# A change to a kernel

A Trainium2 kernel in raw Bass for eight cores. Each change is traced through the code before it is run; then its result is given, and at the end why.

## The inputs

From the reference program:

~~~python
D_MODEL = 1024
BATCH = 1
SEQ = 1024
DEPTH = 1
CHUNK = 64
N_META = 16
N_HEADS = 8
HEAD_DIM = 64
V_HEAD_DIM = 2 * HEAD_DIM
QK_COLS = N_HEADS * 2 * HEAD_DIM
ATTN_WIDTH = N_HEADS * V_HEAD_DIM
ROPE_DIMS = HEAD_DIM // 4
ROPE_THETA = 500000.0
Q_BLOCK = 128
NEG_INF = -1e30
CONV_WIDTH = D_MODEL
CONV_K = 31
SPLIT_IDX = [QK_COLS, 2 * QK_COLS, 2 * QK_COLS + ATTN_WIDTH,
             2 * QK_COLS + ATTN_WIDTH + 2 * CONV_WIDTH]
IN_COLS = 2 * QK_COLS + ATTN_WIDTH + 2 * CONV_WIDTH + 2 * D_MODEL
PEER_HEADS = 8
PEER_KEYS = 128
PEER_N = PEER_KEYS * PEER_KEYS
PEER_DKEY = 256
PEER_TOPK = 16
PEER_TOKEN_BLOCK = 128
LN_EPS = 1e-5
DEEPNORM_ALPHA = (2 * DEPTH) ** 0.25
DEEPNORM_BETA = (8 * DEPTH) ** -0.25
kernel_name = "hybrid_diffattn_conformer_peer_block"
~~~

The reference program's inputs, by name, type and shape, before any split over the cores:

~~~text
x: float32 [1, 1024, 1024]
meta: float32 [16, 1024]
ln_in_g: float32 [1024]
ln_in_b: float32 [1024]
w_in: float32 [1, 1024, 7168]
b_in: float32 [1, 7168]
lambda_q1: float32 [1, 64]
lambda_k1: float32 [1, 64]
lambda_q2: float32 [1, 64]
lambda_k2: float32 [1, 64]
subln_g: float32 [1, 128]
w_attn_proj: float32 [1, 1024, 1024]
dw_kernel: float32 [1, 31, 1024]
dw_bias: float32 [1, 1024]
conv_ln_g: float32 [1, 1024]
conv_ln_b: float32 [1, 1024]
w_conv_proj: float32 [1, 1024, 1024]
b_conv_proj: float32 [1, 1024]
w_out: float32 [1, 1024, 1024]
b_out: float32 [1, 1024]
ln1_g: float32 [1, 1024]
ln1_b: float32 [1, 1024]
peer_wq: float32 [1, 1024, 2048]
peer_subkeys: float32 [1, 8, 2, 128, 128]
peer_u: float32 [1, 16384, 1024]
peer_v: float32 [1, 16384, 1024]
ln2_g: float32 [1, 1024]
ln2_b: float32 [1, 1024]
~~~

## The kernel

This version passes the check below. Parts that the changes do not touch are left out, as marked.

~~~python
import math
import concourse.bass as bass
from concourse import mybir
F32 = mybir.dt.float32
F32R = mybir.dt.float32r
U32 = mybir.dt.uint32
ACT = mybir.ActivationFunctionType
ALU = mybir.AluOpType
AX = mybir.AxisListType
CORES = 8
P = 128
D = 1024
KD = D // P
T = 1024
M = 16
L = T + M
# ... lines 17 to 20 left out
TAPS = 31
PAD = TAPS - 1
K = 16
KEYS = 128
HALF = 4
TILES = T // P + 1
BANK = 512
# ... lines 28 to 33 left out
OWN = PAD
META = PAD + T
COLS = PAD + L
C_QKV = 0
C_GLU = C_QKV + 12
C_QKV2 = C_GLU + 16
C_FILL = C_QKV2 + 12
# ... lines 41 to 80 left out
class Chain:
    def __init__(self, eng, sem):
        self.eng, self.sem, self.n = eng, sem, 0
    def mark(self, ins):
        ins.then_inc(self.sem, 1)
        self.n += 1
        return self.n
    def then(self, ins):
        self.eng.wait_ge(self.sem, self.mark(ins))
def row(ap, n=P):
    return ap.rearrange("(o d) -> o d", o=1).to_broadcast([n, ap.shape[0]])
def tile_cols(t):
    if t == TILES - 1:
        return META, M
    return OWN + t * P, P
def encoder_block(nc, A, out):
    def sem(name):
        return nc.alloc_semaphore(name=name)
    base = 16512
    def place(name, shape, at, dt=F32):
        return nc.alloc_sbuf_tensor_at(name, shape, dt, offset=base + at)
    KB = 1024
    identity = place("identity", [P, P], 0)
# ... lines 104 to 106 left out
    KT = X + 2 * HT
    VA = KT + HALF * L * 4
# ... lines 109 to 111 left out
    v_sb = place("v_sb", [P, TILES, BANK], VA)
    W = VA + TILES * BANK * 4
    h_own = place("h_own", [P, D], W)
    UP = W + 4 * KB
    u_pad = place("u_pad", [P, KD, PAD + P], UP)
    YC = UP + KD * (PAD + P) * 4
    y_conv = place("y_conv", [P, KD, P], YC)
    MK = YC + 4 * KB
    kmask = place("kmask", [P, L], MK, F32R)
    PR = MK + L * 4
    prob = place("prob", [P, 2, L], PR)
    slot_at = [512 + 4 * KB * j for j in range(16)] + [TAIL + 4 * KB, TAIL + 8 * KB, VA, VA + 4 * KB, VA + 14 * KB, PR + 4 * KB]
    raw_slot = [place(f"raw{j}", [P, D], x) for j, x in enumerate(slot_at)]
    part_slot = [place(f"part{j}", [P, D], x, F32R) for j, x in enumerate(slot_at)]
    ring = Ring()
    WT = PR + 2 * L * 4
    wT = place("wT", [P, TILES, P], WT)
    QT = WT + TILES * P * 4
# ... lines 130 to 136 stand in the diff
    k_tok = place("k_tok", [P, 2, BANK], PR)
    rot = place("rot", [P, 4, 8, ROT], PR + 4 * KB)
    glu_t = place("glu_t", [P, 2, PAD + P], YC)
    glu_a = place("glu_a", [P, 2, PAD + P], YC + 1280)
    glu_parts = place("glu_parts", [P, 2, PAD + P], YC + 2560)
    prod = [place("prod0", [P, 4, P], PR + 5 * KB), place("prod1", [P, 4, P], QT + 4 * KB)]
    mask_raw = place("mask_raw", [P, L], QT + 2 * KB)
    qk_bias = place("qk_bias", [P, D], WT)
    def beside(name, r):
        return place(name, [P, BANK], (X + r * COLS * 4 + 640 + 31) // 32 * 32)
# ... lines 147 to 150 left out
    oT_hi = place("oT_hi", [P, 4, P], VA + 8 * KB, F32R)
    oT_lo = place("oT_lo", [P, 4, P], VA + 10 * KB, F32R)
    oT_late = place("oT_late", [P, 4, P], VA + 12 * KB)
    y_tok = place("y_tok", [P, D], UP)
    z = place("z", [P, KD, P], YC)
    o_sq = place("o_sq", [P, 2, HALF, P], YC)
    ln1_g, ln1_b, out_bias = ([beside(f"{x}{f}", 2 * i + f) for f in range(2)]
                              for i, x in enumerate(("ln1_g", "ln1_b", "out_bias")))
    merged = place("merged", [P, D], KT)
# ... lines 160 to 162 left out
    res = place("res", [P, D], KT + 12 * KB)
# ... lines 164 to 166 left out
    h1 = place("h1", [P, D], TAIL)
# ... lines 168 to 175 left out
    ln2_g = place("ln2_g", [P, D], X)
    ln2_b = place("ln2_b", [P, D], X + 4 * KB)
    final = place("final", [P, D], X + 8 * KB)
    sub = place("sub", [P, 2 * HEADS, KEYS], MK)
    q_tok = place("q_tok", [P, 2, BANK], G + 8 * KB)
# ... lines 181 to 207 left out
    hmask = small("hmask", [P, PAD])
# ... lines 209 to 217 left out
    mv = small("mv", [P, 2, 2])
# ... lines 219 to 223 left out
    iota = small("iota", [P, KEYS])
    eps = small("eps", [P, 1])
    ln_sum = small("ln_sum", [P, 2, 3])
# ... lines 227 to 236 stand in the diff
    halved, mask_made, lam_sum, lam_exp = sem("halved"), sem("mask_made"), sem("lam_sum"), sem("lam_exp")
    glu_copied, glu_sum, glu_ev, u_done, u_masked = sem("glu_copied"), sem("glu_sum"), sem("glu_ev"), sem("u_done"), sem("u_masked")
    tap_done, conv_done = sem("tap_done"), sem("conv_done")
    pj, qk_ev, qk_rope, tk, tk_ev, v_ev = (sem(x) for x in ("pj", "qk_ev", "qk_rope", "tk", "tk_ev", "v_ev"))
    at_s, at_mx, at_ex, at_rr, at_mix = (sem("at_" + x) for x in ("s", "mx", "ex", "rr", "mix"))
    at_rest = sem("at_rest")
    at_tr, at_wt, at_o, at_oev = (sem("at_" + x) for x in ("tr", "wt", "o", "oev"))
    y_tr, y_ev, y_var, y_std, y_hat = (sem("y_" + x) for x in ("tr", "ev", "var", "std", "hat"))
    z_tr, z_s, z_hi, z_lo = (sem("z_" + x) for x in ("tr", "s", "hi", "lo"))
    tgb_in, cdb_in, ga_ev, ga_th = (sem(x) for x in ("tgb_in", "cdb_in", "ga_ev", "ga_th"))
    o_small, o_var, o_std, o_norm = (sem("o_" + x) for x in ("small", "var", "std", "norm"))
    o_biased = sem("o_biased")
    o_tr, o_hi, o_lo = (sem("o_" + x) for x in ("tr", "hi", "lo"))
    m_done, m_tr, m_hi, m_lo, m_late = (sem("m_" + x) for x in ("done", "tr", "hi", "lo", "late"))
    o_late = sem("o_late")
    ln1_in, r_var, r_std, h1_done = (sem(x) for x in ("ln1_in", "r_var", "r_std", "h1_done"))
    h_tr, h_hi, h_lo, h_all = (sem("h_" + x) for x in ("tr", "hi", "lo", "all"))
    sub_in = sem("sub_in")
    qy_ev, qy_tr, qy_tev, qy_s, qy_sev = (sem("qy_" + x) for x in ("ev", "tr", "tev", "s", "sev"))
    cv_found, cv_exp, picked, p_tr, p_ev = (sem(x) for x in ("cv_found", "cv_exp", "picked", "p_tr", "p_ev"))
    ge, g_mm, g_ev = (sem(x) for x in ("ge", "g_mm", "g_ev"))
    hot_dve, hot_act, hot_bare = (sem(x) for x in ("hot_dve", "hot_act", "hot_bare"))
    vt, cf_done, ch, cl = sem("vt"), sem("cf_done"), sem("ch"), sem("cl")
    ln2_in, f_first, f_var, f_std = (sem(x) for x in ("ln2_in", "f_first", "f_var", "f_std"))
    f_done, f_out = sem("f_done"), sem("f_out")
    ATTN_ORDER = (2, 3, 0, 1, 6, 7, 4, 5)
    OUT_ORDER = (0, 1, 4, 5, 2, 3, 6, 7)
    def chunk_source(i):
        if C_ATTN <= i < C_OUT:
# ... lines 266 to 271 stand in the diff
    def hi(i):
        return part_slot[ring.hi[i]][:, :]
    def lo(i):
# ... lines 275 to 278 left out
    S = [five[:, 0:L], five[:, 5 * BANK - L:5 * BANK]]
    REST = L - 2 * BANK
    KEY_RUNS = [[(0, BANK), (BANK, BANK), (2 * BANK, REST)], [(REST, BANK), (REST + BANK, BANK), (0, REST)]]
# ... lines 282 to 284 left out
    FILL = 7
    def fill_bank(g):
        return FILL if g < len(FILL_GROUPS) - 1 else 4
# ... lines 288 to 293 stand in the diff
        return [(0, PAD, 0), (PAD, M, META)]
    def ln_bank(f):
        return 6 + f
# ... lines 297 to 302 left out
    def taps_until(u):
        return 4 * u if u <= TILES else 4 * TILES + 5 * (u - TILES)
    def qkv_first(half):
# ... lines 306 to 328 stand in the diff
                    sp.wait_ge(at_o, HEADS)
# ... lines 330 to 337 stand in the diff
            for f in range(2):
                w = slice(f * BANK, f * BANK + BANK)
                sp.wait_ge(f_done, f + 1)
                sp.dma_start(out[:, w], final[:, w]).then_inc(f_out, 16)
            sp.wait_ge(f_out, 32)
        @block.gpsimd
# ... lines 344 to 357 stand in the diff
                             (lamv[:, 0, :], row(A["lambda_q1"])), (lamv[:, 1, :], row(A["lambda_k1"])),
                             (lamv[:, 2, :], row(A["lambda_q2"])), (lamv[:, 3, :], row(A["lambda_k2"])),
                             (sub_g[:, 0:1], A["subln_col"]), (iota[:, :], A["iota"])):
                pool.dma_start(dst, src).then_inc(param_in, 16)
            pool.wait_ge(at_o, HALF)
            pool.dma_start(qk_bias[:, :], row(A["qk_bias"][1])).then_inc(qkb_in, 16)
            pool.wait_ge(used, C_FILL)
            def bias_rows(dst, name, halves, count):
                for g, half_row in zip(halves, dst):
                    pool.dma_start(half_row[:, :], row(A[name][g * BANK:g * BANK + BANK])).then_inc(count, 16)
            bias_rows(tg, "gate_bias", range(4), tgb_in)
            for dst, name, count in ((cd, "b_conv_proj", cdb_in), (v_bias, "v_bias", vb_in), (out_bias, "b_out", ln1_in),
                                     (ln1_g, "ln1_g", ln1_in), (ln1_b, "ln1_b", ln1_in)):
                bias_rows(dst, name, range(2), count)
            pool.wait_ge(used, C_OUT + 6)
            pool.dma_start(sub[:, :, :], A["subkeys"]).then_inc(sub_in, 16)
        @block.tensor
        def _(pe):
            def three(dst, w_hi, w_lo, x_hi, x_lo, first, last):
                nc.tensor.matmul(dst, w_hi, x_hi, start=first, stop=False)
                nc.tensor.matmul(dst, w_hi, x_lo, start=False, stop=False)
                return nc.tensor.matmul(dst, w_lo, x_hi, start=False, stop=last)
            def project(dst, x_hi, x_lo, first_chunk, quarters=range(4), halves=None):
                for q in quarters:
# ... lines 382 to 385 left out
                    for e in range(2):
                        k = 2 * q + e
                        w = slice(e * BANK, e * BANK + BANK)
                        ins = three(dst, x_hi[:, k, :], x_lo[:, k, :], hi(c)[:, w], lo(c)[:, w], k == 0, k == KD - 1)
                    ins.then_inc(used, 1)
            def whole(dst, xs, c, first, last):
                pe.wait_ge(raw_in[ring.raw[c]], ring.landed[c])
                for e in range(2):
                    ins = nc.tensor.matmul(dst, xs[e], raw(c)[:, e * BANK:e * BANK + BANK], start=first and e == 0,
                                           stop=last and e == 1)
                ins.then_inc(used, 1)
            def turn_half(src, f, banks, done, count):
                pe.wait_ge(done, f + 1)
                for k in range(4):
                    ins = nc.tensor.transpose(PS[:, banks[f], k * P:k * P + P],
                                              src[:, (4 * f + k) * P:(4 * f + k + 1) * P], identity[:, :])
                ins.then_inc(count, 1)
            def turn(src, banks, count):
                for f in range(2):
                    for k in range(4):
                        ins = nc.tensor.transpose(PS[:, banks[f], k * P:k * P + P],
                                                  src[:, (4 * f + k) * P:(4 * f + k + 1) * P], identity[:, :])
                    ins.then_inc(count, 1)
            def turn_ln(j):
                n = LN_ROWS[j]
                src = h_own[:, :] if j == 0 else xn[:, j % 2, :]
                pe.wait_ge(ln_xn, j + 1)
                if j:
                    pe.wait_ge(ln_lo, 2 * j)
                for f in range(2):
                    for k in range(4):
# ... lines 417 to 423 stand in the diff
                    pe.wait_ge(glu_copied, x)
                c = C_GLU + x
                pe.wait_ge(lo_made, ring.made[c])
# ... lines 427 to 436 left out
            def branch_piece(x):
# ... lines 438 to 441 left out
                elif g and q == 0:
# ... lines 443 to 445 left out
                project(PS[:, fill_bank(g), :], zT_hi if conv else own_hi, zT_lo if conv else own_lo, C_FILL + 4 * g,
                        [q])
            def qkv_unit(half, u):
# ... lines 449 to 461 stand in the diff
                        k = 2 * q + e
                        w = slice(e * BANK, e * BANK + BANK)
                        ins = three(PS[0:n, bank, :], hT_hi[:, k, c0:c0 + n], hT_lo[:, k, c0:c0 + n],
                                    hi(c)[:, w], lo(c)[:, w], k == 0, k == KD - 1)
                    if one:
                        ins.then_inc(used, 1)
                if not one:
                    ins.then_inc(pj, 1)
            def turn_qk(half, u):
# ... lines 471 to 474 left out
                for h in range(HALF):
                    ins = nc.tensor.transpose(PS[:, 4 + u % 2, h * P:h * P + n], k_tok[0:n, u % 2, h * P:h * P + P],
                                              identity[0:n, 0:n])
# ... lines 478 to 500 left out
            def turn_weights(half, h, runs):
# ... lines 502 to 506 left out
                for b in runs:
# ... lines 508 to 510 left out
                    for j in range(j0, j0 + count):
                        n = P if j < TILES - 1 else M
                        bank, at = W_AT[j]
                        ins = nc.tensor.transpose(PS[0:n, bank, at:at + P], prob[:, 1, j * P:j * P + n],
                                                  identity[:, :])
                    ins.then_inc(at_tr, 1)
            def sum_values(half, h):
                g = half * HALF + h
                for j in range(TILES):
                    if j == 0:
                        pe.wait_ge(at_wt, 3 * g + 2)
                    elif j == W_RUNS[2][0]:
                        pe.wait_ge(at_wt, 3 * g + 3)
                    n = P if j < TILES - 1 else M
                    ins = nc.tensor.matmul(PS[:, 6, 0:P], wT[0:n, j, :], v_sb[0:n, j, h * P:h * P + P],
                                           start=(j == 0), stop=(j == TILES - 1))
# ... lines 527 to 542 stand in the diff
                        pe.wait_ge(at_oev, HALF)
                        pe.wait_ge(glu_copied, 2 * KD)
                        turn(y_conv[:, :, :].rearrange("p k t -> p (k t)"), (6, 7), y_tr)
# ... lines 546 to 549 left out
                if half == 0:
                    pe.wait_ge(ln_lo, 2 * TILES)
# ... lines 552 to 577 left out
            for f in range(2):
# ... lines 579 to 581 left out
                for k in range(HALF):
                    ins = nc.tensor.transpose(PS[:, 6 + f, k * P:k * P + P], o_all[:, f * HALF + k, :], identity[:, :])
                ins.then_inc(o_tr, 1)
            def early(dst, x_hi, x_lo, first_chunk, first, last):
                for e in range(2):
                    c = first_chunk + e
                    pe.wait_ge(lo_made, ring.made[c])
                    for y in range(2):
                        k, w = 2 * e + y, slice(y * BANK, y * BANK + BANK)
                        ins = three(dst, x_hi[:, k, :], x_lo[:, k, :], hi(c)[:, w], lo(c)[:, w], first and k == 0,
                                    last and k == 3)
                    ins.then_inc(used, 1)
            def late(dst, x, first_chunk, first, last):
                for e in range(2):
                    whole(dst, [x[:, 2 * e + y, :] for y in range(2)], first_chunk + e, first and e == 0, last and e == 1)
# ... lines 597 to 613 left out
            def turn_query(g):
# ... lines 615 to 617 left out
                for j in range(4):
                    ins = nc.tensor.transpose(PS[:, 2 + g % 2, j * P:j * P + P], q_tok[:, g % 2, j * P:j * P + P],
                                              identity[:, :])
# ... lines 621 to 646 left out
            def turn_act(b):
# ... lines 648 to 652 left out
                for j in range(4):
                    ins = nc.tensor.transpose(PS[:, 2 + b % 2, j * P:j * P + P],
                                              act_tab[:, (4 * b + j) * P:(4 * b + j + 1) * P], identity[:, :])
                ins.then_inc(vt, 1)
            pe.wait_ge(h_all, 1)
            for i in range(C_V - C_U):
# ... lines 659 to 668 left out
                elif i == 1:
                    score_query(3)
                elif i == PICKS:
                    pe.wait_ge(picked, 1)
                    for j in range(3):
                        ins = nc.tensor.transpose(PS[:, 2, j * P:j * P + P],
                                                  pick[:, j, :, :].rearrange("p h k -> p (h k)"), identity[:, :])
                    ins.then_inc(p_tr, 1)
                elif i >= COEFS and i - COEFS in (0, 2):
# ... lines 678 to 680 left out
            def second(i, f):
# ... lines 682 to 684 left out
                w = slice(f * BANK, f * BANK + BANK)
# ... lines 686 to 700 left out
        def _(act):
            made = 0
            def high(upto):
                nonlocal made
                for i in range(made, min(upto, CHUNKS)):
                    if i in WHOLE:
                        continue
                    act.wait_ge(raw_in[ring.raw[i]], ring.landed[i])
                    if ring.parts_before[i] is not None:
                        act.wait_ge(used, ring.parts_before[i] + 1)
                    nc.scalar.activation(hi(i), raw(i), ACT.Copy).then_inc(hi_made, 1)
                made = max(made, min(upto, CHUNKS))
# ... lines 713 to 725 stand in the diff
                act.wait_ge(ln_var, j + 1)
                n, u = LN_ROWS[j], j % 2
                nc.scalar.activation(std[0:n, u, 1:2], std[0:n, u, 0:1], ACT.Sqrt).then_inc(ln_std, 1)
            def high_ln(j):
                for f in range(2):
                    act.wait_ge(ln_tr, 2 * j + f + 1)
                    for r0, n, c0 in ln_cols(j):
                        ins = nc.scalar.activation(hT_hi[:, 4 * f:4 * f + 4, c0:c0 + n],
                                                   half_tiles(ln_bank(f), f)[:, :, r0:r0 + n], ACT.Copy)
                    ins.then_inc(ln_hi, 1)
            def high_turned(dst, banks, turned, count, scale=1.0, halves=range(2)):
                for f in halves:
                    act.wait_ge(turned, f + 1)
                    nc.scalar.activation(dst[:, 4 * f:4 * f + 4, :], half_tiles(banks[f], f), ACT.Copy,
# ... lines 740 to 745 left out
            def tap_products(upto):
                nonlocal taken
                for x in range(taken, min(upto, 2 * TAPS)):
# ... lines 749 to 753 left out
                    for y in range(4):
                        j = 4 * q + y
                        src = u_pad[:, j, k:k + P]
                        if k == 0:
                            ins = nc.scalar.activation(y_conv[:, j, :], src, ACT.Identity, bias=chan[:, 2, j:j + 1],
                                                       scale=taps[:, j, 0:1])
                        else:
                            ins = nc.scalar.activation(prod[q][:, y, :], src, ACT.Copy, scale=taps[:, j, k:k + 1])
# ... lines 762 to 764 left out
            high(1)
            high_ln(0)
            high(2)
            root(1)
            high(4)
            act.wait_ge(eps_set, 1)
            ln_moments(2)
            def qk_copy(half, u):
# ... lines 773 to 779 stand in the diff
            def v_copy(half, u):
                t = unit_tile(u)
                _, n = tile_cols(t)
                qkv_done(act, half, u)
                nc.scalar.activation(v_sb[0:n, t, :], PS[0:n, u % 4, :], ACT.Copy).then_inc(v_ev, 1)
            def exp_map(half, h, m):
# ... lines 786 to 793 left out
                nc.scalar.activation(prob[:, m, :], S[m], ACT.Exp, bias=negmax[:, m:m + 1],
                                     accum_out=sums[:, g % 2, m:m + 1]).then_inc(at_ex, 1)
            def weights_copy(g, runs):
                for b in runs:
# ... lines 798 to 803 left out
                    if b == 2:
                        bank, at = W_AT[TILES - 1]
                        ins = nc.scalar.activation(wT[0:M, TILES - 1, :], PS[0:M, bank, at:at + P], ACT.Copy)
# ... lines 807 to 812 left out
            def squares(f):
                act.wait_ge(o_biased, f + 1)
                nc.scalar.activation(o_sq[:, 1, :, :], o_all[:, f * HALF:f * HALF + HALF, :], ACT.Square,
                                     scale=2.0 ** -70).then_inc(o_small, 1)
            for half in range(2):
                first = qkv_first(half)
                fill = C_FILL if half else C_GLU
                if half:
# ... lines 821 to 832 stand in the diff
                        high(fill + 2)
                    if 1 <= u <= 10:
                        qk_copy(half, u - 1)
                    if half == 1 and u == 2 * TILES:
                        for f in range(2):
                            act.wait_ge(y_tr, f + 1)
                            nc.scalar.activation(y_tok[:, f * BANK:f * BANK + BANK], PS[:, 6 + f, :],
# ... lines 840 to 844 left out
                    elif u == TILES + 2:
                        act.wait_ge(mask_in, 32)
# ... lines 847 to 855 left out
                high(fill + 4)
                exp_map(half, 0, 0)
                exp_map(half, 0, 1)
                if half:
                    for f in range(2):
                        act.wait_ge(z_tr, f + 1)
                        for k in range(4 * f, 4 * f + 4):
                            ins = nc.scalar.activation(z[:, k, :], PS[:, 5 + f, (k % 4) * P:(k % 4 + 1) * P], ACT.Silu,
                                                       bias=chan[:, 4, k:k + 1], scale=chan[:, 3, k:k + 1])
                        ins.then_inc(z_s, 1)
                for h in range(HALF):
# ... lines 867 to 869 left out
                    high(fill + 4 * h + AHEAD[half] + 6)
# ... lines 871 to 877 left out
                    high(fill + 4 * h + AHEAD[half] + 8)
                    if half == 0:
                        glu_out(2 * h + 1)
                    elif h == 0:
# ... lines 882 to 886 left out
                    elif h == 1:
# ... lines 888 to 892 left out
            high(C_FILL + 22)
            squares(1)
            high(C_ATTN)
            act.wait_ge(o_var, 1)
            nc.scalar.activation(o_ms[:, 1, :], o_ms[:, 1, :], ACT.Sqrt).then_inc(o_std, 1)
            high(C_ATTN + 2)
            high(C_ATTN + 3)
# ... lines 900 to 902 left out
            high(C_ATTN + 4)
            gate_out(len(FILL_GROUPS) - 1)
            high(C_OUT + 1)
            high_turned(mT_hi, (2, 3), m_tr, m_hi, 0.5, [0])
            high(C_OUT + 4)
            act.wait_ge(m_tr, 2)
            nc.scalar.activation(mT_late[:, :, :], half_tiles(3, 1), ACT.Copy, scale=0.5).then_inc(m_late, 1)
            high(C_QUERY + 2)
# ... lines 911 to 926 left out
            for g in range(4):
                high(C_QUERY + 4 * g + 8)
# ... lines 929 to 954 left out
            for i in range(C_V - C_U):
                n, q = divmod(i, 4)
                high(C_U + i + 5)
                if q == 3:
                    act.wait_ge(used, C_U + i + 1)
                    nc.scalar.activation(act_tab[:, n * BANK:n * BANK + BANK], PS[:, 6 + n % 2, :],
# ... lines 961 to 964 left out
                elif i == 1:
                    score_copy(3)
                elif i == SEARCH + 24:
                    act.wait_ge(cv_found, 1)
                    nc.scalar.activation(pick[:, 2, :, :], pick[:, 2, :, :], ACT.Exp).then_inc(cv_exp, 1)
                elif i == PICKS:
# ... lines 971 to 973 left out
                elif i in (COEFS + 2, COEFS + 5):
# ... lines 975 to 979 left out
            for i in range(KEYS):
                high(C_V + i + 5)
# ... lines 982 to 986 left out
        def _(dve):
            c = Chain(dve, chain)
            made = 0
            def low(upto):
                nonlocal made
                for i in range(made, min(upto, CHUNKS)):
                    if i in WHOLE:
                        continue
                    dve.wait_ge(hi_made, ring.made[i])
                    nc.vector.tensor_tensor(lo(i), raw(i), hi(i).bitcast(F32),
                                            ALU.subtract).then_inc(lo_made, 1)
                made = max(made, min(upto, CHUNKS))
            def moments(x, n, u, count):
                nc.vector.bn_stats(stats[0:n, 0, :], x[0:n, 0:BANK])
                c.then(nc.vector.bn_stats(stats[0:n, 1, :], x[0:n, BANK:D]))
                variance(n, u, count)
            def variance(n, u, count):
                c.then(nc.vector.bn_aggr(mv[0:n, u, :], stats[0:n, :, :].rearrange("p a b -> p (a b)")))
                nc.vector.tensor_scalar(std[0:n, u, 0:1], mv[0:n, u, 1:2], LN_EPS, None, ALU.add).then_inc(count, 1)
            def norm(j):
# ... lines 1007 to 1022 stand in the diff
            def low_ln(j):
                for f in range(2):
                    dve.wait_ge(ln_hi, 2 * j + f + 1)
                    for r0, n, c0 in ln_cols(j):
                        ins = nc.vector.tensor_tensor(hT_lo[:, 4 * f:4 * f + 4, c0:c0 + n],
                                                      half_tiles(ln_bank(f), f)[:, :, r0:r0 + n],
                                                      hT_hi[:, 4 * f:4 * f + 4, c0:c0 + n].bitcast(F32), ALU.subtract)
                    ins.then_inc(ln_lo, 1)
            def low_turned(dst, high_part, banks, high_made, count, scale, halves=range(2)):
                for f in halves:
                    k = slice(4 * f, 4 * f + 4)
                    dve.wait_ge(high_made, f + 1)
                    nc.vector.scalar_tensor_tensor(dst[:, k, :], half_tiles(banks[f], f), scale,
                                                   high_part[:, k, :].bitcast(F32), ALU.mult,
                                                   ALU.subtract).then_inc(count, 1)
            def glu_add(x):
# ... lines 1039 to 1042 left out
                dst = (glu_a if value else glu_t)[:, j % 2, :]
                if x:
                    dve.wait_ge(glu_sum, x)
                nc.vector.tensor_copy(glu_parts[:, :, :], PS[:, FILL, 0:2 * (PAD + P)]
                                      .rearrange("p (s t) -> p s t", s=2)).then_inc(glu_copied, 1)
                dve.wait_ge(glu_copied, x + 1)
                nc.vector.scalar_tensor_tensor(dst, glu_parts[:, 0, :], chan[:, 1 - value, j:j + 1],
# ... lines 1050 to 1074 left out
            norm(0)
            low(1)
            low_ln(0)
            low(2)
            norm(1)
            low(4)
            def qk_out(half, u):
                t = unit_tile(u)
                _, n = tile_cols(t)
                done = half * 10 + u
# ... lines 1085 to 1091 stand in the diff
                dve.wait_ge(qk_rope, done)
                xm = x.rearrange("p (x d) -> p x d", d=HD)
                r1, r2 = xm[:, :, 0:ROT], xm[:, :, ROT:2 * ROT]
                cs, sn = (y[0:n, t, :].unsqueeze(1).to_broadcast([n, 8, ROT]) for y in (cos_t, sin_t))
                for j, (a, b) in enumerate(((r1, cs), (r2, sn), (r2, cs), (r1, sn))):
                    ins = nc.vector.tensor_tensor(rot[0:n, j, :, :], a, b, ALU.mult)
                c.then(ins)
                nc.vector.tensor_tensor(r1, rot[0:n, 0, :, :], rot[0:n, 1, :, :], ALU.subtract)
# ... lines 1100 to 1116 left out
            def branch_add(x):
                kind, g = FILL_GROUPS[x]
                dst = tg[g] if kind == "gate" else cd[g]
# ... lines 1120 to 1122 left out
                nc.vector.tensor_tensor(dst[:, :], PS[:, fill_bank(x), :], dst[:, :], ALU.add).then_inc(ga_ev, 1)
# ... lines 1124 to 1136 left out
            for half in range(2):
                first = qkv_first(half)
                fill = C_FILL if half else C_GLU
                if half == 1:
                    dve.wait_ge(u_done, KD)
                    nc.vector.tensor_tensor(u_pad[:, :, 0:PAD], u_pad[:, :, 0:PAD],
                                            hmask[:, :].unsqueeze(1).to_broadcast([P, KD, PAD]),
# ... lines 1144 to 1159 stand in the diff
                        low(fill + 2)
                    if u <= TILES:
                        qk_out(half, u)
                    if half:
                        add_taps(taps_until(u))
                    if half == 1 and u == 2 * TILES:
                        dve.wait_ge(y_ev, 2)
                        moments(y_tok, P, 0, y_var)
                        dve.wait_ge(y_std, 1)
                        c.then(nc.vector.reciprocal(std[:, 0, 1:2], std[:, 0, 1:2]))
                        nc.vector.tensor_scalar(y_tok[:, :], y_tok[:, :], mv[:, 0, 0:1], std[:, 0, 1:2], ALU.subtract,
                                                ALU.mult).then_inc(y_hat, 1)
                if half == 0:
                    dve.wait_ge(param_in, 9 * 16)
# ... lines 1174 to 1178 left out
                    c.then(nc.vector.tensor_tensor(lam[:, 2:3], lam[:, 0:1], lam[:, 1:2], ALU.subtract))
# ... lines 1180 to 1185 left out
                low(fill + 3)
                if half == 0:
                    glu_add(1)
                low(fill + 4)
                mix(half, 0)
                for h in range(HALF):
                    low(fill + 4 * h + AHEAD[half] + 4)
                    if h + 1 < HALF:
                        maxima(half, h + 1)
                    if half == 0:
                        glu_add(4 * h + 2)
                        low(fill + 4 * h + 7)
                        glu_add(4 * h + 3)
                        glu_mix(2 * h)
                    else:
                        branch_add(h)
                        low(fill + 4 * h + AHEAD[half] + 6)
                    if half == 1 and h == 0:
                        for f in range(2):
                            k = slice(4 * f, 4 * f + 4)
                            dve.wait_ge(z_hi, f + 1)
                            nc.vector.tensor_tensor(zT_lo[:, k, :], z[:, k, :], zT_hi[:, k, :].bitcast(F32),
                                                    ALU.subtract).then_inc(z_lo, 1)
                    if half == 1 and h == 1:
                        mean_squares(0)
                    if half == 1 and h == 2:
                        dve.wait_ge(ln1_in, 96)
                        for f in range(2):
                            w = slice(f * BANK, f * BANK + BANK)
                            nc.vector.scalar_tensor_tensor(h_own[:, w], h_own[:, w], ALPHA, out_bias[f][:, :], ALU.mult,
                                                           ALU.add).then_inc(halved, 1)
                    if h + 1 < HALF:
                        mix(half, h + 1)
                        if half == 0:
                            glu_add(4 * h + 4)
                            low(fill + 4 * h + 8)
# ... lines 1222 to 1224 left out
            low(C_FILL + 22)
            mean_squares(1)
            low(C_FILL + 23)
# ... lines 1228 to 1237 left out
            low(C_ATTN)
# ... lines 1239 to 1248 left out
            low(C_ATTN + 3)
            low_turned(oT_lo, oT_hi, (6, 7), o_hi, o_lo, sub_g[:, 1:2], [0])
            low(C_ATTN + 7)
# ... lines 1252 to 1255 left out
            for f in range(2):
                w = slice(f * BANK, f * BANK + BANK)
# ... lines 1258 to 1304 left out
            def search(x):
# ... lines 1306 to 1327 left out
                elif x == 21:
                    nc.vector.tensor_tensor(pick[:, 2, :, :], cv[:, :, :], cv[:, :, 0:1].to_broadcast([P, HEADS, K]),
                                            ALU.subtract).then_inc(cv_found, 1)
# ... lines 1331 to 1373 left out
            def low_coef(b):
                dve.wait_ge(ch, b + 1)
                nc.vector.tensor_tensor(c_lo[:, b % 2, :, :], gate_tab[:, 4 * b:4 * b + 4, :],
                                        c_hi[:, b % 2, :, :].bitcast(F32), ALU.subtract).then_inc(cl, 1)
# ... lines 1378 to 1437 left out
    for half in range(2):
# ... lines 1439 to 1472 left out
    for core in range(CORES):
        order = [core] + [x for x in range(CORES) if x != core]
        flat = frames.reshape(T, D)
        before = flat[core * P - PAD:core * P] if core else np.concatenate([meta[:PAD - M], meta])
# ... lines 1477 to 1504 left out
~~~

## The check

Each version is built for the chip and then run in the instruction-level simulator with its race detector on. The run must end, and the outputs must be finite and agree with the reference within bounds. A version can fail by a data race, a semaphore race, a deadlock, NaN or inf, wrong values, a read of memory that it has not written, or a refusal by the build. The simulator fills memory that was never written with NaN and refuses most reads of bytes that still belong to an earlier tile.

## Change 1, to the kernel above

~~~diff
--- before.py
+++ after.py
@@ -130,7 +130,7 @@
     qT = place("qT", [P, HALF, P], QT)
     o_all = place("o_all", [P, HEADS, P], QT + 2 * KB)
     SM = QT + 6 * KB + 64
-    xin = place("xin", [P, 2, D], VA)
+    xin = [place(f"xin{j}", [P, D], x) for j, x in enumerate((VA, VA + 4 * KB, MK))]
     xn = place("xn", [P, 2, D], VA + 8 * KB)
     ln_g = place("ln_g", [P, D], UP)
     ln_b = place("ln_b", [P, D], UP + 4 * KB)
@@ -227,10 +227,11 @@
     PS = nc.alloc_psum_tensor("ps", [P, 8, BANK], F32)
     raw_in = [sem(f"raw_in{j}") for j in range(SLOTS)]
     hi_made, lo_made, used = sem("hi_made"), sem("lo_made"), sem("used")
-    first_in, rope_in, mask_in, param_in = sem("first_in"), sem("rope_in"), sem("mask_in"), sem("param_in")
+    identity_in, ln_g_in, ln_b_in = sem("identity_in"), sem("ln_g_in"), sem("ln_b_in")
+    rope_in, mask_in, param_in = sem("rope_in"), sem("mask_in"), sem("param_in")
     qkb_in, vb_in = sem("qkb_in"), sem("vb_in")
-    x_first = [sem("x_first0"), sem("x_first1")]
-    x_in = [sem("x_in0"), sem("x_in1")]
+    x_first = [sem(f"x_first{j}") for j in range(3)]
+    x_in = [sem(f"x_in{j}") for j in range(3)]
     x_used, ln_var, ln_std, ln_xn = sem("x_used"), sem("ln_var"), sem("ln_std"), sem("ln_xn")
     ln_tr, ln_hi, ln_lo = sem("ln_tr"), sem("ln_hi"), sem("ln_lo")
     chain, act_chain, eps_set = sem("chain"), sem("act_chain"), sem("eps_set")
@@ -266,6 +267,9 @@
             return A["weights"][C_ATTN + ATTN_ORDER[i - C_ATTN]]
         if C_OUT <= i < C_QUERY:
             return A["weights"][C_OUT + OUT_ORDER[i - C_OUT]]
+        for first in (C_QKV, C_QKV2):
+            if first <= i < first + 8:
+                return A["weights"][first + (i - first + 4) % 8]
         if i < C_U:
             return A["weights"][i]
         return A["u"][i - C_U] if i < C_V else A["v"][i - C_V]
@@ -288,6 +292,7 @@
     def half_tiles(bank, f, n=P):
         return PS[:, bank, :].rearrange("p (k c) -> p k c", k=4)[:, :, 0:n]
     LN_ROWS = [P] * 8 + [PAD + M]
+    LN_AT = [3, 3, 2, 1, 0, 0, 0, 0]
     def ln_cols(j):
         if j < TILES - 1:
             return [(0, P, OWN + j * P)]
@@ -306,23 +311,28 @@
         return C_QKV2 if half else C_QKV
     def qkv_done(eng, half, u):
         first = qkv_first(half)
-        if u == 0:
+        if u == TILES - 1:
             eng.wait_ge(used, first + 4)
         elif u == TILES:
             eng.wait_ge(used, first + 8)
         elif u == 2 * TILES:
             eng.wait_ge(used, first + 12)
         else:
-            eng.wait_ge(pj, half * 16 + (u if u < TILES else u - 1))
+            eng.wait_ge(pj, half * 16 + (u + 1 if u < TILES else u - 1))
     def unit_tile(u):
-        return 0 if u == 0 else (u - 1) % TILES
+        return u if u < TILES else 0 if u == TILES else u - TILES - 1
+    def landed_x(eng, j):
+        if j < 3:
+            eng.wait_ge(x_first[j], 16)
+        else:
+            eng.wait_ge(x_in[j % 3], 16 * (j // 3))
     with nc.Block() as block:
         @block.sync
         def _(sp):
-            sp.dma_start(xin[:, 0, :], A["x"][0]).then_inc(x_first[0], 16)
-            for dst, src in ((ln_g[:, :], row(A["ln_in_g"])), (ln_b[:, :], row(A["ln_in_b"])),
-                             (identity[:, :], A["identity"])):
-                sp.dma_start(dst, src).then_inc(first_in, 16)
+            sp.dma_start(xin[0][:, :], A["x"][0]).then_inc(x_first[0], 16)
+            sp.dma_start(identity[:, :], A["identity"]).then_inc(identity_in, 16)
+            sp.dma_start(ln_g[:, :], row(A["ln_in_g"])).then_inc(ln_g_in, 16)
+            sp.dma_start(ln_b[:, :], row(A["ln_in_b"])).then_inc(ln_b_in, 16)
             in_values = min(i for i in range(CHUNKS) if ring.raw[i] >= 18)
             for i in range(CHUNKS):
                 if i == in_values:
@@ -330,8 +340,10 @@
                 if ring.raw_before[i] is not None:
                     sp.wait_ge(used, ring.raw_before[i] + 1)
                 sp.dma_start(raw(i), chunk_source(i)).then_inc(raw_in[ring.raw[i]], 16)
-                if i == 1:
-                    sp.dma_start(xin[:, 1, :], A["x"][1]).then_inc(x_first[1], 16)
+                if i == 0:
+                    sp.dma_start(xin[1][:, :], A["x"][1]).then_inc(x_first[1], 16)
+                elif i == 3:
+                    sp.dma_start(xin[2][:, :], A["x"][2]).then_inc(x_first[2], 16)
             sp.wait_ge(vt, 8)
             sp.dma_start(ln2_g[:, :], row(A["ln2_g"])).then_inc(ln2_in, 16)
             sp.dma_start(ln2_b[:, :], row(A["ln2_b"])).then_inc(ln2_in, 16)
@@ -344,14 +356,14 @@
         def _(pool):
             for dst, src in ((cos_t[:, :, :], A["rope_cos"]), (sin_t[:, :, :], A["rope_sin"])):
                 pool.dma_start(dst, src).then_inc(rope_in, 16)
-            for j in range(2, TILES):
+            pool.wait_ge(x_used, 1)
+            pool.dma_start(qk_bias[:, :], row(A["qk_bias"][0])).then_inc(qkb_in, 16)
+            for j in range(3, TILES):
                 pool.wait_ge(x_used, j - 1)
                 if j < TILES - 1:
-                    pool.dma_start(xin[:, j % 2, :], A["x"][j]).then_inc(x_in[j % 2], 16)
+                    pool.dma_start(xin[j % 3][:, :], A["x"][j]).then_inc(x_in[j % 3], 16)
                 else:
-                    pool.dma_start(xin[0:PAD + M, j % 2, :], A["halo_meta"]).then_inc(x_in[j % 2], 16)
-                if j == 2:
-                    pool.dma_start(qk_bias[:, :], row(A["qk_bias"][0])).then_inc(qkb_in, 16)
+                    pool.dma_start(xin[j % 3][0:PAD + M, :], A["halo_meta"]).then_inc(x_in[j % 3], 16)
             for dst, src in ((mask_raw[:, :], A["kmask"]), (qsel_raw[:, :], A["qsel"])):
                 pool.dma_start(dst, src).then_inc(mask_in, 16)
             for dst, src in ((chan[:, :, :], A["chan"]), (taps[:, :, :], A["taps"]), (hmask[:, :], A["hmask"]),
@@ -417,7 +429,7 @@
                         ins = nc.tensor.transpose(PS[:, ln_bank(f), k * P:k * P + n],
                                                   src[0:n, (4 * f + k) * P:(4 * f + k + 1) * P], identity[0:n, 0:n])
                     ins.then_inc(ln_tr, 1)
-            pe.wait_ge(first_in, 48)
+            pe.wait_ge(identity_in, 16)
             def glu_piece(x):
                 n = PAD + P
                 if x:
@@ -449,13 +461,15 @@
                 t = unit_tile(u)
                 c0, n = tile_cols(t)
                 bank = u % 4
-                first = qkv_first(half) + (0 if u == 0 else 4 if u <= TILES else 8)
-                one = u in (0, TILES, 2 * TILES)
+                first = qkv_first(half) + (0 if u < TILES else 4 if u == TILES else 8)
+                one = u in (TILES - 1, TILES, 2 * TILES)
                 if u >= 4 + 10:
                     pe.wait_ge(v_ev, half * TILES + u - 13)
                 elif u >= 4:
                     pe.wait_ge(qk_ev, half * 10 + u - 3)
                 for q in range(4):
+                    if half == 0 and u + 1 < TILES and q == LN_AT[u]:
+                        turn_ln(u + 1)
                     c = first + q
                     pe.wait_ge(lo_made, ring.made[c])
                     for e in range(2):
@@ -527,16 +541,12 @@
                 ins.then_inc(at_o, 1)
             turn_ln(0)
             for half in range(2):
-                if half == 0:
-                    pe.wait_ge(ln_lo, 2)
-                else:
+                if half:
                     pe.wait_ge(at_ex, 2 * HALF)
                     pe.wait_ge(at_wt, 3 * HALF)
                 for u in range(2 * TILES + 1):
-                    if half == 0 and 1 <= u <= TILES:
-                        if u < TILES:
-                            turn_ln(u)
-                        pe.wait_ge(ln_lo, 2 * u)
+                    if half == 0 and u < TILES:
+                        pe.wait_ge(ln_lo, 2 * u + 2)
                     qkv_unit(half, u)
                     if half == 1 and u == 2 * TILES - 1:
                         pe.wait_ge(conv_done, 2 * (TAPS - 1))
@@ -713,13 +723,13 @@
             c = Chain(act, act_chain)
             def ln_moments(j):
                 n, u = LN_ROWS[j], j % 2
-                act.wait_ge(x_in[u], 16 * (j // 2))
+                landed_x(act, j)
                 act.wait_ge(ln_tr, 2 * (j - 1))
                 total, shift, square = (ln_sum[0:n, u, x:x + 1] for x in range(3))
-                c.then(nc.scalar.activation(xn[0:n, u, :], xin[0:n, u, :], ACT.Identity, accum_out=total))
+                c.then(nc.scalar.activation(xn[0:n, u, :], xin[j % 3][0:n, :], ACT.Identity, accum_out=total))
                 nc.scalar.activation(mv[0:n, u, 0:1], total, ACT.Copy, scale=1.0 / D)
                 c.then(nc.scalar.activation(shift, total, ACT.Copy, scale=-1.0 / D))
-                c.then(nc.scalar.activation(xn[0:n, u, :], xin[0:n, u, :], ACT.Square, bias=shift, accum_out=square))
+                c.then(nc.scalar.activation(xn[0:n, u, :], xin[j % 3][0:n, :], ACT.Square, bias=shift, accum_out=square))
                 nc.scalar.activation(std[0:n, u, 1:2], square, ACT.Sqrt, bias=eps[0:n, :],
                                      scale=1.0 / D).then_inc(ln_std, 1)
             def root(j):
@@ -773,7 +783,7 @@
                 c0, n = tile_cols(unit_tile(u))
                 act.wait_ge(tk, half * 10 + u + 1)
                 src = half_tiles(4 + u % 2, 0, n)
-                if u == 0:
+                if u == TILES:
                     nc.scalar.activation(qT[:, :, :], src, ACT.Copy, scale=HD ** -0.5).then_inc(tk_ev, 1)
                 else:
                     nc.scalar.activation(kT[:, :, c0 - OWN:c0 - OWN + n], src, ACT.Copy).then_inc(tk_ev, 1)
@@ -821,12 +831,12 @@
                     act.wait_ge(u_masked, 1)
                 high(first + 6)
                 for u in range(2 * TILES + 1):
-                    if half == 0 and 1 <= u < TILES:
-                        high_ln(u)
-                        if u + 2 < TILES:
-                            ln_moments(u + 2)
-                    if u == 0:
-                        high(first + 10)
+                    if half == 0 and u + 1 < TILES:
+                        high_ln(u + 1)
+                        if u + 3 < TILES:
+                            ln_moments(u + 3)
+                    if u == TILES - 1:
+                        high(first + 8)
                     if u == TILES:
                         high(first + 12)
                     if u == TILES + 3:
@@ -1007,16 +1017,18 @@
                 n, u = LN_ROWS[j], j % 2
                 dst = h_own[:, :] if j == 0 else xn[0:n, u, :]
                 if j < 2:
-                    dve.wait_ge(x_first[u], 16)
-                    moments(xin[:, u, :], n, u, ln_var)
+                    landed_x(dve, j)
+                    moments(xin[j % 3], n, u, ln_var)
                     if j == 0:
-                        dve.wait_ge(first_in, 48)
+                        dve.wait_ge(ln_g_in, 16)
                 else:
                     dve.wait_ge(ln_std, j + 1)
-                nc.vector.scalar_tensor_tensor(dst, xin[0:n, u, :], mv[0:n, u, 0:1], ln_g[0:n, :], ALU.subtract,
+                nc.vector.scalar_tensor_tensor(dst, xin[j % 3][0:n, :], mv[0:n, u, 0:1], ln_g[0:n, :], ALU.subtract,
                                                ALU.mult).then_inc(x_used, 1)
                 dve.wait_ge(ln_std, j + 1)
                 c.then(nc.vector.reciprocal(std[0:n, u, 1:2], std[0:n, u, 1:2]))
+                if j == 0:
+                    dve.wait_ge(ln_b_in, 16)
                 dve.wait_ge(x_used, j + 1)
                 nc.vector.scalar_tensor_tensor(dst, dst, std[0:n, u, 1:2], ln_b[0:n, :], ALU.mult,
                                                ALU.add).then_inc(ln_xn, 1)
@@ -1085,7 +1097,7 @@
                 qkv_done(dve, half, u)
                 if u >= 2:
                     dve.wait_ge(tk, done - 1)
-                bias = qk_bias[0:n, (0 if u == 0 else BANK):(BANK if u == 0 else D)]
+                bias = qk_bias[0:n, (0 if u == TILES else BANK):(BANK if u == TILES else D)]
                 x = k_tok[0:n, u % 2, :]
                 nc.vector.tensor_tensor(x, PS[0:n, u % 4, :], bias, ALU.add).then_inc(qk_ev, 1)
                 dve.wait_ge(qk_ev, done + 1)
@@ -1144,16 +1156,15 @@
                                             ALU.mult).then_inc(u_masked, 1)
                     dve.wait_ge(at_tr, 3 * HALF)
                 low(first + 6)
-                low(first + 8)
                 dve.wait_ge(qkb_in, 16 * (half + 1))
                 dve.wait_ge(rope_in, 32)
                 for u in range(2 * TILES + 1):
-                    if half == 0 and 1 <= u < TILES:
-                        if u + 1 < TILES:
-                            norm(u + 1)
-                        low_ln(u)
-                    if u == 1:
-                        low(first + 10)
+                    if half == 0 and u + 1 < TILES:
+                        if u + 2 < TILES:
+                            norm(u + 2)
+                        low_ln(u + 1)
+                    if u == TILES - 1:
+                        low(first + 8)
                     if u == TILES:
                         low(first + 12)
                     if u == TILES + 3:
~~~

### Trace

1. Hunks in order.
 - `xin` becomes three [P, D] tiles at VA, VA+4 KB and MK.
 - `first_in` splits into `identity_in`, `ln_g_in`, `ln_b_in`; `x_first` and `x_in` grow to three each.
 - `chunk_source` rotates the first eight chunks of each QKV group by four.
 - `LN_AT` is new.
 - `qkv_done`, `unit_tile`, `first`, `one`: K tiles are u=0..8, Q is u=9, V is u=10..18.
 - `landed_x` is new; SP and Pool loads are re-ordered; `qk_bias` loads earlier.
 - PE calls `turn_ln(u + 1)` inside `qkv_unit`.
 - ACT and DVE loops shift LN work one unit earlier; `high`/`low` of chunks 6 and 7 move to u=8.
 - The Q branches of `qk_copy` and `qk_out` move from u==0 to u==TILES.

2. Space for `xin[2]`. MK holds L*4 = 4160 bytes; the tile needs 4096. `ln_b` ends at UP+8192, while MK = UP+5056+4096 = UP+9152. `glu_parts` ends at YC+2560+1264 = YC+3824, below MK. No overlap with early buffers. `xn` starts at VA+8 KB, just after `xin[1]`.

3. Does `kmask`, also at MK, get written while tile 8 (8%3=2) is still read there? The mask work printed on ACT is at u == TILES+2 = 11. By u=10 ACT has run `qk_copy(half, 9)`, waiting `tk` ≥ 10. That follows PE's turn of unit 9, which needs DVE's `qk_out(9)`, and DVE ran `norm(8)` at u=6. The read is ordered first.

4. v_sb over `xin[0]` and `xin[1]`: `v_copy` at u=10 waits `pj` ≥ 9. PE reached there after `ln_lo` ≥ 18, so every norm had finished. Ordered.

5. Slot reuse. Pool for tile j waits `x_used` ≥ j-1. The previous occupant is j-3, whose last read gives count j-2, so the wait is one stricter than needed. ACT's reads of tile j-3 precede its `ln_std` increment, which DVE waits for before that `x_used`. Closed for j=3 (2), j=5 (4), j=8 (7).

6. Semaphore values. `x_in[0]` serves tiles 3 and 6: waits 16*(3//3)=16 and 16*(6//3)=32. `x_in[1]` serves 4, 7; `x_in[2]` serves 5, 8, likewise. The Trainium skill's DMA page warns that two DMAs in flight on one semaphore can fill each other's count. Tile 6 is issued only after `x_used` ≥ 5, when tile 3 has landed and been read. No mixing. Each `x_first[j]` gets one DMA.

7. New parameter waits. DVE waits `ln_g_in` before the first `ln_g` read and `ln_b_in` before the first `ln_b` read, both at j=0, ahead of all later norms on that engine. PE waits `identity_in` 16 before `turn_ln(0)`. All printed users of `first_in` are replaced.

8. Unit counts. Per half, `pj` increments at u=0..7 (1..8) and u=10..17 (9..16). `qkv_done` asks u+1 for u<9 and u-1 for u>9: u=0→1, u=7→8, u=10→9, u=17→16. Matches. u=8, 9 and 18 increment `used` four times each, to first+4, +8, +12, as waited. Chunk 0 of the group now carries `weights[first+4]`, the K columns, and K units use chunks 0–3; Q uses 4–7 holding weights 0–3. `qk_out` picks BANK:D for K and 0:BANK at u==9, agreeing with `qk_copy` to `qT`. `unit_tile(9)`=0, `unit_tile(10)`=0, `unit_tile(18)`=8.

9. PSUM banks. Unit u uses u%4; at u=4 it waits `qk_ev` ≥ 1 (unit 0 evacuated), at u=13 ≥ 10, at u=14 `v_ev` ≥ 1. LN turns go to banks 6 and 7, so a turn between quarters does not touch the open group's bank or its written bits. `turn_ln(j)` waits `ln_lo` ≥ 2*j; inside unit u=j-1 that equals the 2u+2 already waited.

10. LN cycle, first trip. PE unit 0 needs `ln_lo` ≥ 2 and chunks 0–2 before `turn_ln(1)` at q=3; DVE did `norm(1)` and `low(4)` before its loop. ACT u=0 runs `high_ln(1)`, then `ln_moments(3)` needing `x_used` ≥ 2 and `ln_tr` ≥ 4: both arise without ACT's later work. DVE u=0: `norm(2)` needs `ln_std` 3 from the pre-loop `ln_moments(2)`; then `low_ln(1)`, then `qk_out(0)`. PE unit 1 needs `ln_lo` 4, which precedes `qk_out(0)`. No cycle.

11. Middle trip, u=4. PE needs `ln_lo` ≥ 10 from DVE u=3 and `qk_ev` ≥ 1; `turn_ln(5)` at q=0 needs `norm(5)`, run at DVE u=3. `norm(6)` at DVE u=4 needs `ln_moments(6)`, run at ACT u=3 after `ln_tr` ≥ 10, that is, the turn of tile 4 in unit 3. `xn` parity: tile 6 rewrites `xn[0]` only after tile 4 is turned. Last: `turn_ln(8)` in unit 7 with `norm(8)` from u=6, then `low_ln(8)` at u=7 gives `ln_lo` 18 for unit 8. Closes.

12. Does keeping the K chunks until u=8 starve the ring? `high(first + 6)` and `low(first + 6)` now stand before a loop in which `used` first moves at u=8; if `parts_before` of chunk 4 or 5 named chunk 0–3, ACT would block before `high_ln(1)`, and PE with it. Ring's lines are left out. `low` waits only on `hi_made` while `raw_before` waits on `used`, which suggests two slots per chunk: six chunks take 12, against 18 slots below the index-18 group held for `at_o`. The printed lines show no wait of chunk 4 or 5 on chunk 0–3, but do not exclude it.

13. Chunks 6 and 7 at u=8. Should their slots need `used` up to 4, PE unit 8 supplies it, needing only chunks 0–3, `ln_lo` 18 and `qk_ev` 5, all earlier on DVE. At u=9, `high(first + 12)` may need `used` up to 8, supplied by unit 9 from chunks 4–7, already made. The second half has the same shape. Moving 6 and 7 out of the pre-loop calls avoids the obvious cycle.

14. `qk_bias` load: Pool waits `x_used` ≥ 1, and DVE waits `qkb_in` after `norm(1)`. Order holds. In half 1, K unit 0 overwrites `kT` after `tk`, which follows the earlier score matmuls on in-order PE. The second-half `at_tr` and `at_ex` waits remain.

15. No fault follows from the printed lines. The riskiest new access is tile 8 in MK against `kmask`, closed by `act.wait_ge(tk, half * 10 + u + 1)`; the residual doubt is the unseen ring allocation, which would show as a deadlock. The forecast is a pass.

Verdict before the run: it passes the check (chance of passing: 77 in 100).

### Result

The version passed the check. It also gave the right result on a Trainium2 chip.

## Why change 1 passed

A near version failed with a data race:

~~~text
RaceCondition: Single-core race (core 0)
WRITE(xin2_107) without proper synchronization with prior op WRITE(ln_b_110) that updates ln_b_in to 16, but this WRITE only waited on ln_b_in >= 0. Both are SDMA packets (numbered per (queue, engine) ring, over the whole run, in the order their producers registered them): prior is packets on HWDGE queue of SP (qSPDynamicHW) engines 0,1,2,3,4,5,6,7,8,9,10,11,12,13,14,15 (#3 on engine 0); current is packets on HWDGE queue of SP (qSPDynamicHW) engines 0,1,2,3,4,5,6,7,8,9,10,11,12,13,14,15 (#9 on engine 0): same ring (engine 0), but no packet from #3 up to (not including) #9 carries DMB or WB, an [cut]
[cut]
~~~

From that version to this one:

~~~diff
--- before.py
+++ after.py
@@ -131,5 +131,5 @@
     o_all = place("o_all", [P, HEADS, P], QT + 2 * KB)
     SM = QT + 6 * KB + 64
-    xin = [place(f"xin{j}", [P, D], x) for j, x in enumerate((VA, VA + 4 * KB, YC))]
+    xin = [place(f"xin{j}", [P, D], x) for j, x in enumerate((VA, VA + 4 * KB, MK))]
     xn = place("xn", [P, 2, D], VA + 8 * KB)
     ln_g = place("ln_g", [P, D], UP)
@@ -231,4 +231,5 @@
     rope_in, mask_in, param_in = sem("rope_in"), sem("mask_in"), sem("param_in")
     qkb_in, vb_in = sem("qkb_in"), sem("vb_in")
+    x_first = [sem(f"x_first{j}") for j in range(3)]
     x_in = [sem(f"x_in{j}") for j in range(3)]
     x_used, ln_var, ln_std, ln_xn = sem("x_used"), sem("ln_var"), sem("ln_std"), sem("ln_xn")
@@ -322,9 +323,12 @@
         return u if u < TILES else 0 if u == TILES else u - TILES - 1
     def landed_x(eng, j):
-        eng.wait_ge(x_in[j % 3], 16 * (j // 3 + 1))
+        if j < 3:
+            eng.wait_ge(x_first[j], 16)
+        else:
+            eng.wait_ge(x_in[j % 3], 16 * (j // 3))
     with nc.Block() as block:
         @block.sync
         def _(sp):
-            sp.dma_start(xin[0][:, :], A["x"][0]).then_inc(x_in[0], 16)
+            sp.dma_start(xin[0][:, :], A["x"][0]).then_inc(x_first[0], 16)
             sp.dma_start(identity[:, :], A["identity"]).then_inc(identity_in, 16)
             sp.dma_start(ln_g[:, :], row(A["ln_in_g"])).then_inc(ln_g_in, 16)
@@ -338,7 +342,7 @@
                 sp.dma_start(raw(i), chunk_source(i)).then_inc(raw_in[ring.raw[i]], 16)
                 if i == 0:
-                    sp.dma_start(xin[1][:, :], A["x"][1]).then_inc(x_in[1], 16)
+                    sp.dma_start(xin[1][:, :], A["x"][1]).then_inc(x_first[1], 16)
                 elif i == 3:
-                    sp.dma_start(xin[2][:, :], A["x"][2]).then_inc(x_in[2], 16)
+                    sp.dma_start(xin[2][:, :], A["x"][2]).then_inc(x_first[2], 16)
             sp.wait_ge(vt, 8)
             sp.dma_start(ln2_g[:, :], row(A["ln2_g"])).then_inc(ln2_in, 16)
~~~

The place most likely to break is the third input tile. `ln_b = place("ln_b", [P, D], UP + 4 * KB)` covers UP+4096 to UP+8192. YC is UP + 8 × 158 × 4 = UP+5056, so the near version's `xin2` at YC covered UP+5056 to UP+9152 and shared 3136 bytes per partition with `ln_b`.

SP issues the `ln_b` load and later, after raw chunk 3, the `xin[2]` load, with no wait on `ln_b_in` between them. Counting from #0, SP issues x0, identity, `ln_g`, `ln_b` (#3), raw 0, x1, raw 1, 2, 3, then `xin[2]` (#9), which are the message's two numbers. The Trainium skill's DMA page gives the deciding rule: placing two DMAs on one engine and queue does not order their writes. The message reports the same, with no barrier packet between #3 and #9.

This version uses `enumerate((VA, VA + 4 * KB, MK))`. MK is YC + 4096 = UP+9152, which is 960 bytes past the end of `ln_b`, so that pair shares no bytes and needs no order. The later tenant `kmask` holds 4160 bytes at MK. ACT reaches its `mask_in` wait at u = 11, after `qk_copy` of unit 9, which follows `norm(8)` on DVE.

The trace in hindsight. The forecast was right. For the race shown, step 2 decided it: MK = UP+9152 against an `ln_b` end of UP+8192. Step 3 closed the later `kmask` use of the same bytes, though the line that writes `kmask` is left out.

Step 13 holds for DVE alone in "out of the pre-loop calls": only DVE's `low(first + 8)` stood before the loop, while ACT made chunks 6 and 7 inside it, at `if u == 0: high(first + 10)`.

Steps 12 and 13 rested on the left-out Ring; "two slots per chunk" was a guess. The pass settles that doubt as far as a deadlock goes, in the simulator and in the chip run; it does not confirm the slot count.

To carry over. When a change adds an input buffer at an offset that later stages own, add up in bytes every tensor live at that moment, parameter rows included. Two DMAs issued by SP with no semaphore wait between them are not ordered where their destinations overlap.
